# A change to a kernel

A Trainium2 kernel in Tile. Each change is traced through the code before it is run; then its result is given, and at the end why.

## The inputs

From the reference program:

~~~python
D_MODEL = 1024
BATCH = 1
SEQ = 512
DEPTH = 2
GRID_W = 64
CTX_LEN = 256
HEAD_DIM = 64
H_ATT = 6
H_KV = 2
H_RET = 4
H_SSD = 6
SSD_GROUPS = 2
SSD_STATE = 128
SSD_CONV = 5
D_ATT = H_ATT * HEAD_DIM
D_KV = H_KV * HEAD_DIM
D_RET = H_RET * HEAD_DIM
D_SSD = H_SSD * HEAD_DIM
D_XBC = D_SSD + 2 * SSD_GROUPS * SSD_STATE
D_MIX = D_ATT + D_RET + D_SSD
D_FF = 4 * D_MODEL
IN_SPLITS = (D_ATT, D_KV, D_KV, D_RET, D_RET, D_RET, D_RET, D_SSD, D_XBC, 2 * H_SSD)
D_IN = sum(IN_SPLITS)
Q_BLOCK = 128
CHUNK = 128
ROPE_THETA = 10000.0
EPS = 1e-6
F32 = jnp.float32
kernel_name = 'hybrid_parallel_heads_dit_block'
_first_inputs = setup_inputs
_narrow_inputs = setup_inputs
~~~

The reference program's inputs, by name, type and shape:

~~~text
x: float32 [1, 512, 1024]
c: float32 [1, 1024]
ctx: float32 [1, 256, 1024]
c_ctx: float32 [1024]
w_mod: float32 [2, 1024, 6144]
b_mod: float32 [2, 6144]
norm_g: float32 [2, 4, 1024]
w_in: float32 [2, 1024, 2956]
w_out: float32 [2, 1024, 1024]
q_norm_g: float32 [2, 64]
k_norm_g: float32 [2, 64]
ret_decay_logit: float32 [2, 2, 4]
ret_gn_g: float32 [2, 256]
ret_gn_b: float32 [2, 256]
ssd_conv_w: float32 [2, 5, 896]
ssd_conv_b: float32 [2, 896]
ssd_dt_bias: float32 [2, 2, 6]
ssd_a_log: float32 [2, 2, 6]
ssd_d: float32 [2, 6]
ssd_norm_g: float32 [2, 384]
w_ff1: float32 [2, 1024, 4096]
w_ff2: float32 [2, 4096, 1024]
~~~

## The kernel

This version passes the check below. Parts that the changes do not touch are left out, as marked.

~~~python
from contextlib import ExitStack
import numpy as np
import concourse.bass as bass
import concourse.tile as tile
from concourse import mybir
from concourse._compat import with_exitstack
F32 = mybir.dt.float32
F32R = mybir.dt.float32r
F16 = mybir.dt.float16
I32 = mybir.dt.int32
BF16 = mybir.dt.bfloat16
AF = mybir.ActivationFunctionType
ALU = mybir.AluOpType
AX = mybir.AxisListType
PSUM = bass.MemoryType.PSUM
DRAM = bass.MemoryType.DRAM
D = 1024
SEQ = 512
CTX = 256
TOK = SEQ + CTX
DEPTH = 2
KC = D // 128
FF = 4 * D
GRID_W = 64
THETA = 10000.0
EPS = 1e-6
C_ID, C_TU, C_TL, C_COS, C_SIN, C_END = 0, 128, 256, 384, 640, 896
REL = 256
QA, KA, VA, QR, KR, VR, GR, Z0, XBC, DT0 = 0, 384, 512, 640, 896, 1152, 1408, 1664, 2048, 2944
R_B, R_G, R_CW, R_CB, R_SG, R_END = 0, 48, 80, 115, 122, 125
P_QG, P_KG, P_DTB, P_AL, P_RD, P_SD, P_END = 0, 64, 128, 140, 152, 160, 166
# ... lines 32 to 52 left out
def bc(ap, axis, n):
    a = ap.unsqueeze(axis)
    shape = list(a.shape)
    shape[axis] = n
    return a.broadcast_to(shape)
def run(gen, n=99):
    for _ in range(n):
        if next(gen, 0) == 0:
            break
# ... lines 62 to 91 left out
):
    nc = tc.nc
    V, S, G, T = nc.vector, nc.scalar, nc.gpsimd, nc.tensor
    def dump(name, ap):
        if dbg is not None and name in dbg:
            nc.sync.dma_start(dbg[name], ap)
    cp = ctx.enter_context(tc.tile_pool(name="cp", bufs=1))
    sm = ctx.enter_context(tc.tile_pool(name="sm", bufs=2))
    wp = ctx.enter_context(tc.tile_pool(name="wp", bufs=1))
    pp = ctx.enter_context(tc.tile_pool(name="pp", bufs=2, space=PSUM))
    dp = ctx.enter_context(tc.tile_pool(name="dp", bufs=1, space=DRAM))
    def pA(shape, name):
        return pp.tile(shape, F32, tag="pa", name=name)
    def pB(shape, name):
        return pp.tile(shape, F32, tag="pb", name=name)
    def pC(shape, name):
        return pp.tile(shape, F32, tag="pc", name=name)
    ident = cp.tile([128, 128], F32, name="ident")
    nc.sync.dma_start(ident, cst_d[:, C_ID : C_ID + 128])
    sel = cp.tile([128, 4], F32, name="sel")
# ... lines 112 to 115 left out
    for n in (2, 4):
        grp[n] = cp.tile([128, n], F32, name=f"grp{n}")
# ... lines 118 to 120 left out
    epsc = cp.tile([128, 1], F32, name="epsc")
    G.memset(epsc, EPS)
    onehot = cp.tile([128, 12], F32R, name="onehot")
    V.tensor_tensor(onehot, ident[:, 0:12], ident[:, 32:44], ALU.add)
    def transpose(o, i):
        T.transpose(o, i, ident[: i.shape[0], : i.shape[0]])
    def rsqrt(y, xin, n, use):
        h = sm.tile([128, n], F32, tag=f"rh_{use}", name="rq_h", bufs=2 if use in ("x", "qk") else 1)
        t = sm.tile([128, n], F32, tag=f"rt_{use}", name="rq_t", bufs=2 if use in ("x", "qk") else 1)
        i = t.bitcast(I32)
        V.tensor_single_scalar(i, xin.bitcast(I32), 1, ALU.arith_shift_right)
        V.tensor_scalar(y.bitcast(I32), i, -1.0, float(0x5F3759DF), ALU.mult, ALU.add)
        V.tensor_scalar(h, xin, -0.5, None, ALU.mult)
        for _ in range(3):
            if n == 1:
                V.scalar_tensor_tensor(t, y, h, y, ALU.mult, ALU.mult)
            else:
                V.tensor_tensor(t, y, y, ALU.mult)
                V.tensor_tensor(t, t, h, ALU.mult)
            V.scalar_tensor_tensor(y, t, 1.5, y, ALU.add, ALU.mult)
    def rsqrt_mean(y, ssum, use, D=D, n=1):
        h = sm.tile([128, n], F32, tag=f"mh_{use}", name="rm_h", bufs=3 if n == 1 else 1)
        t = sm.tile([128, n], F32, tag=f"mt_{use}", name="rm_t", bufs=3 if n == 1 else 1)
        S.activation(t, ssum, AF.Sqrt, scale=1.0 / D, bias=epsc)
        V.tensor_scalar(h, ssum, -0.5 / D, -0.5 * EPS, ALU.mult, ALU.add)
        V.reciprocal(y, t)
        if n == 1:
            V.scalar_tensor_tensor(t, y, h, y, ALU.mult, ALU.mult)
        else:
            V.tensor_tensor(t, y, y, ALU.mult)
            V.tensor_tensor(t, t, h, ALU.mult)
        V.scalar_tensor_tensor(y, t, 1.5, y, ALU.add, ALU.mult)
    def softplus(y, xin, n):
        e = sm.tile([128, n], F32, tag="sp_e", name="sp_e", bufs=1)
        s = sm.tile([128, n], F32, tag="sp_s", name="sp_s", bufs=1)
        q = sm.tile([128, n], F32, tag="sp_q", name="sp_q", bufs=1)
# ... lines 157 to 168 left out
    def wraw(src, shape, name):
        r = wp.tile([128, 1024], F32, tag="wr", name=f"wr_{name}", bufs=3)
        v = r[:, : shape[1] * shape[2]].rearrange("p (a b) -> p a b", a=shape[1])
        for s_ap, c0, n0 in src:
            nc.sync.dma_start(v[:, :, c0 : c0 + n0], s_ap)
        return v
    def wunit(src, shape, name, lo_eng=None, pool=None):
        h = (pool or wp).tile([128, 2144 if pool is None else 2048], F32R, tag="wh", name=f"wh_{name}", bufs=2 if name[:2] == "o1" and pool else 1 if pool else 3)
        l = (pool or wp).tile([128, 2144 if pool is None else 2048], F32R, tag="wl", name=f"wl_{name}", bufs=2 if name[:2] == "o1" and pool else 1 if pool else 3)
# ... lines 178 to 187 left out
    def wcols(w, k0, cols):
        return lambda a0, an: [(krows(w, k0 + a0, an, c, n), o, n) for c, o, n in cols]
    def krows(w, k0, kn, c0, cn):
        return w[k0 * 128 : (k0 + kn) * 128, c0 : c0 + cn].rearrange("(k p) n -> p k n", p=128)
    crow = sm.tile([R_END, 128], F32, tag="prow", name="crow", bufs=1)[0:16]
# ... lines 193 to 196 left out
    craw = sm.tile([128, 16], F32, tag="craw", name="craw")
    cth = sm.tile([128, 16], F32, tag="cth", name="cth")
    S.activation(craw, cps, AF.Copy, scale=0.5)
    S.activation(cth, craw, AF.Tanh)
    csil = cp.tile([128, KC, 2], F32, name="csil")
    V.scalar_tensor_tensor(csil.rearrange("p k v -> p v k"), cth.rearrange("p (v k) -> p v k", v=2), 1.0,
                           craw.rearrange("p (v k) -> p v k", v=2), ALU.add, ALU.mult)
    chl = cp.tile([128, KC, 4], F32R, name="chl")
    V.tensor_copy(chl[:, :, 0:4:2], csil)
    V.tensor_tensor(chl[:, :, 1:4:2], csil, chl[:, :, 0:4:2].bitcast(F32), ALU.subtract)
    grow = [dp.tile([2, 2, D], F32, name=f"grow{l}") for l in range(DEPTH)]
    pcol = [cp.tile([128, R_END], F32, name=f"pcol{l}") for l in range(DEPTH)]
    abc = [cp.tile([128, 4, KC, 2], F32, name=f"abc{l}") for l in range(DEPTH)]
    def load_pcol(l):
        r = sm.tile([R_END, 128], F32, tag="prow", name=f"prow{l}", bufs=1)
# ... lines 212 to 224 left out
    def mod_cols(l, sec, q, nrow):
# ... lines 226 to 233 left out
        t = sm.tile([128, 2, 4], F32, tag="mc_t", name=f"mc{l}_{sec}")
# ... lines 235 to 239 left out
        else:
            u = sm.tile([128, 4, 4], F32, tag="mc_u", name=f"mu{l}_{sec}")
# ... lines 242 to 251 left out
        else:
# ... lines 253 to 255 left out
            r = sm.tile([R_END, 128], F32, tag="prow", name=f"grow{l}_{sec}", bufs=1)[:8]
# ... lines 257 to 260 left out
    def mod_exact(l, sec, raw, row):
        q = pB([2, 512], f"mq{l}_{sec}")
        for k in range(KC):
            v = raw(f"m{l}_{sec}_{k}")
            nc.sync.dma_start(v, w_mod[l, k * 128 : (k + 1) * 128, sec * 512 : (sec + 1) * 512])
            T.matmul(q, csil[:, k, :], v, start=k == 0, stop=k == KC - 1)
            yield
        r = row([2, 512], f"mr{l}_{sec}")
        S.activation(r, q, AF.Copy)
        mod_cols(l, sec, r, 2)
    def mod_whole(l, sec, row):
        q = pB([2, 512], f"mq{l}_{sec}")
        for u in range(4):
            r = wraw(wcols(w_mod[l], 0, [(sec * 512, 0, 512)])(2 * u, 2), (128, 2, 512), f"m{l}_{sec}_{u}")
            for k in range(2):
                T.matmul(q, csil[:, 2 * u + k, :], r[:, k], start=u + k == 0, stop=u + k == 4)
            if u == 3:
                r = row([2, 512], f"mr{l}_{sec}")
                S.activation(r, q, AF.Copy)
            yield
        mod_cols(l, sec, r, 2)
# ... lines 282 to 318 left out
    def cond_cols(n):
        m = 128 // n
        K = D // m
        r = sm.tile([R_END, 128], F32, tag="prow", name="crow_g", bufs=1)
# ... lines 323 to 327 left out
        a = sm.tile([128, 2 * K], F32, tag=f"cg_a{n}", name="cg_a", bufs=1)
        t = sm.tile([128, 2 * K], F32, tag="cg_t", name="cg_t", bufs=1)
        S.activation(a, q, AF.Copy, scale=0.5)
# ... lines 331 to 333 left out
    def mod_groups(secs, acc, cs):
        n = len(secs)
        m = 128 // n
        for k in range(D // m):
            if k % 2 == 0:
                r2 = wp.tile([128, 1024], F32, tag="wr", name=f"wr_mg{secs[0][0]}_{secs[0][1]}_{k}", bufs=3).rearrange(
# ... lines 340 to 355 left out
        r = sm.tile([128, 2, 4, n], F32, tag="mg_r", name=f"mg{secs[0][0]}_{secs[0][1]}", bufs=1)
# ... lines 357 to 360 left out
    def gate_row(pool, l, which, stream):
        g = pool.tile([128, D], F32, tag="gate", name=f"gr{l}{which}{stream}")
        nc.sync.dma_start(g, grow[l][which, stream].partition_broadcast(128))
        return g
    def norm_stat(src, junk, root=True):
        ss = sm.tile([128, 1], F32, tag="nss", name="nss", bufs=3)
        rs = sm.tile([128, 1], F32, tag="nrs", name="nrs", bufs=3)
        S.activation(junk, src, AF.Square, accum_out=ss)
        if root:
            rsqrt_mean(rs, ss, "n")
            return rs
        V.tensor_scalar(ss, ss, 1.0 / D, EPS, ALU.mult, ALU.add)
        rsqrt(rs, ss, 1, "x")
        return rs
    def modulate(q, xv, tt, l, which, hT, lo_eng=None, ks=(0, KC), cut=KC // 2):
        st = 0 if tt < 4 else 1
        for k in range(*ks):
            A = abc[l][:, 2 * which, k, st : st + 1]
            B = abc[l][:, 2 * which + 1, k, st : st + 1]
# ... lines 380 to 387 left out
    def norm_tile(src, xh, tt, l, which, hT, lo_eng=None, half_bank=None):
        rs = norm_stat(src, xh)
        S.activation(xh, src, AF.Copy, scale=rs)
        if half_bank:
            q = [half_bank([128, 4, 128], f"nps{j}") for j in range(2)]
            q = [q[k // 4][:, k % 4, :] for k in range(KC)]
        else:
            q = pA([128, KC, 128], "nps")
            q = [q[:, k, :] for k in range(KC)]
        for k in range(KC):
            transpose(q[k], xh[:, k * 128 : (k + 1) * 128])
        modulate(q, xh.rearrange("p (k t) -> p k t", k=KC), tt, l, which, hT, lo_eng)
    def mm3(o, a, b, first, last):
        T.matmul(o, a[0], b[0], start=first, stop=False)
        T.matmul(o, a[0], b[1], start=False, stop=False)
        T.matmul(o, a[1], b[0], start=False, stop=last)
    xmid = [dp.tile([TOK, D], F32, name=f"xmid{l}") for l in range(DEPTH)]
    xend = dp.tile([TOK, D], F32, name="xend")
    def rows(ap, tt):
        return ap[tt * 128 : (tt + 1) * 128, :]
    def x_in(l, tt):
        if l == 0:
            return rows(x[0], tt) if tt < 4 else rows(xctx[0], tt - 4)
        return rows(xend, tt)
    def tiles(pool, name, n=6):
        return (pool.tile([128, n, KC, 128], F32R, tag="bigh", name=f"{name}_h"),
                pool.tile([128, n, KC, 128], F32R, tag="bigl", name=f"{name}_l"))
    def big(pool, name, ntok=TOK):
        return (pool.tile([128, KC, ntok], F32R, tag="bigh", name=f"{name}_h"),
                pool.tile([128, KC, ntok], F32R, tag="bigl", name=f"{name}_l"))
    def kv_unit(l):
        return wunit(wcols(w_in[l], 0, [(KA, 0, 256), (DT0, 256, 12)]), (128, 8, 268), f"kv{l}")
    def xbc_unit(l, js, eng=None):
        n = 128 * len(js)
        return wunit(wcols(w_in[l], 0, [(XBC + js[0] * 128, 0, n)]), (128, 8, n), f"xbc{l}{js[0]}", eng)
    def mixers(l, mp, hT, alloc_mix, kvw=None):
        wc = l < DEPTH - 1
        NQ = 6 if wc else 4
        NT = NQ * 128
        t3 = lambda shape, name, dt=F32: mp.tile(shape, dt, tag="t3", name=f"{name}{l}", bufs=4)
        u3 = lambda shape, name, dt=F32: mp.tile(shape, dt, tag="u3", name=f"{name}{l}", bufs=6)
        n9 = lambda shape, name, dt=F32: mp.tile(shape, dt, tag="n9", name=f"{name}{l}", bufs=2)
        m6 = lambda shape, name, dt=F32: mp.tile(shape, dt, tag="m6", name=f"{name}{l}", bufs=3)
        s1 = lambda shape, name, dt=F32: mp.tile(shape, dt, tag="s1", name=f"{name}{l}", bufs=3)
        par = pars[l]
        cst = mp.tile([128, C_END - C_TU], F32, tag="cst", name=f"cst{l}")
# ... lines 434 to 438 left out
        rel = mp.tile([128, REL], F32, tag="rel", name=f"rel{l}")
        nc.sync.dma_start(rel, rel_d)
        qad = dp.tile([TOK, 384], F32, name=f"qad{l}")
        kad = dp.tile([TOK, 128], F32, name=f"kad{l}")
        vad = dp.tile([TOK, 128], F32, name=f"vad{l}")
        qrd = dp.tile([TOK, 256], F32, name=f"qrd{l}")
        krd = dp.tile([TOK, 256], F32, name=f"krd{l}")
        vrd = dp.tile([TOK, 256], F32, name=f"vrd{l}")
        sgd = dp.tile([TOK, 256], F32, name=f"sgd{l}")
        szd = dp.tile([TOK, 384], F32, name=f"szd{l}")
        ssdd = dp.tile([TOK, 384], F32, name=f"ssdd{l}")
        attd = dp.tile([384, TOK], F32, name=f"attd{l}")
        tv = lambda d, n=6: d[0 : n * 128].rearrange("(t p) c -> p t c", p=128)
        v3 = lambda ap: ap.rearrange("p (h d) -> p h d", d=64)
        v4 = lambda ap: ap.rearrange("p (h x d) -> p h x d", x=2, d=32)
        hh, hl = hT
        def tm_group(name, n, cols, nt, consume, banks=(pB,), us=None):
            us = us or [wunit(wcols(w_in[l], 4 * u, cols), (128, 4, n), f"{name}{l}{u}", G if name == "qa" else None) for u in range(2)]
            for tt in range(nt):
                q = banks[tt % len(banks)]([128, 512], f"{name}p{l}{tt}")
                for k in range(KC):
                    u, i = divmod(k, KC // len(us))
                    mm3(q[:, :n], (hh[:, tt, k, :], hl[:, tt, k, :]), (us[u][0][:, i, :], us[u][1][:, i, :]), k == 0, k == KC - 1)
                consume(tt, q)
                yield
        def stage(n, name):
            return mp.tile([128, 512], F32, tag="st", name=f"st_{name}{l}", bufs=3)[:, :n]
        def rope(st, t, nh):
            t2 = s1([128, 384], "rp")[:, : nh * 64]
            sv = sinv[:, t].rearrange("p (x d) -> p x d", x=2)
            G.tensor_tensor(v4(t2)[:, :, :, 0:16], v4(st)[:, :, :, 16:32], bc(sv[:, :, 0:16], 1, nh), ALU.mult)
            G.tensor_tensor(v4(t2)[:, :, :, 16:32], v4(st)[:, :, :, 0:16], bc(sv[:, :, 16:32], 1, nh), ALU.mult)
            G.tensor_tensor(v3(st), v3(st), bc(cosv[:, t], 1, nh), ALU.mult)
            G.tensor_tensor(st, st, t2, ALU.add)
        def qk_norm(q, st, t, nh, goff, ms=None):
            n = nh * 64
            late = ms is not None
            if not late:
                ms = sm.tile([128, 8], F32, tag="qk_m", name="qk_m")[:, :nh]
                rs = sm.tile([128, 8], F32, tag="qk_r", name="qk_r")[:, :nh]
# ... lines 479 to 489 left out
        dtr = cp.tile([128, 6, 12], F32, tag="dtr", name=f"dtr{l}")
        kvr = {}
        kvt = m6([128, 6, 256], "kvt")
        def c_kv(t, q):
            if t % 3 == 0 and l == 0:
                kvr[t // 3] = kvt[:, t : t + 3, :]
            elif t % 3 == 0:
                kvr[t // 3] = wp.tile([128, D], F32, tag="wr", name=f"kvr{l}{t}", bufs=3)[:, 0:768].rearrange(
                    "p (t c) -> p t c", t=3)
            S.activation(kvr[t // 3][:, t % 3, :], q[:, 0:256], AF.Copy)
            V.tensor_tensor(dtr[:, t, :], q[:, 256:268], par[:, P_DTB : P_DTB + 12], ALU.add)
# ... lines 501 to 505 left out
        def kv_post():
            for i in range(2):
# ... lines 508 to 511 left out
                ms = sm.tile([128, 3, 2], F32, tag="km", name=f"km{l}{i}")
                rs = sm.tile([128, 3, 2], F32, tag="kr", name=f"kr{l}{i}")
# ... lines 514 to 524 left out
        def mod_secs(*secs):
            if l == 0:
                for s in secs:
                    yield from (mod_whole if s in (6,7,8,9,) else mod_split)(0, s, lambda shape, name: mp.tile([128, 512], F32, tag="fcol", name=name)[: shape[0]])
        def chain(*gens):
            for g in gens:
                yield from g
        mods_gen = mod_secs(*range(4, 10))
        dtv = mp.tile([128, 6, 12], F32, tag="dtv", name=f"dtv{l}")
        la = mp.tile([128, 6, 12], F32, tag="la", name=f"la{l}")
        fcol = mp.tile([128, 512], F32, tag="fcol", name=f"fcol{l}")[:, :384].rearrange("p (t c) -> p t c", t=6)
        wst = mp.tile([128, 6, 12], F32, tag="wst", name=f"wst{l}")
        dec = mp.tile([128, 6, 12], F32, tag="dec", name=f"dec{l}")
        expf = mp.tile([128, 6, 12], F32, tag="expf", name=f"expf{l}")
        ncol = mp.tile([128, 6, 12], F32, tag="ncol", name=f"ncol{l}")
        frow = u3([128, TOK], "frow", F32R)
        def decays():
            softplus(dtv.rearrange("p a b -> p (a b)"), dtr.rearrange("p a b -> p (a b)"), 72)
            ea = sm.tile([128, 12], F32, tag="ea", name=f"ea{l}")
# ... lines 544 to 567 left out
        BT, CT = {}, {}
# ... lines 569 to 608 left out
        for js in ((3, 4), (5, 6), (0, 1), (2,)):
            h, lo = kvw[1] if js[0] == 3 and len(kvw) > 1 else xbc_unit(l, js)
            for i, j in enumerate(js):
# ... lines 612 to 615 left out
                if j == 5:
                    decays()
        y_tok = n9([128, 6, 384], "y_tok")
        gfb = {}
        def ssd_mask(g):
            q = pA([128, 6, 128], f"G{l}{g}")
            for t in range(NQ):
                T.matmul(q[:, t, :], BT[g][:, tcol(t) : tcol(t) + 128], CT[g][:, tcol(t) : tcol(t) + 128], start=True, stop=True)
            gfb[g] = m6([128, 2, 6, 128], f"gfb{g}")
            V.tensor_tensor(gfb[g][:, 0, :NQ], q[:, :NQ], bc(triu, 1, NQ), ALU.mult)
            V.tensor_tensor(gfb[g][:, 1, :NQ], q[:, :NQ], gfb[g][:, 0, :NQ], ALU.subtract)
        mats = {}
        def ssd_head_a(h):
            g = h // 3
            gf = gfb[g]
            a = t3([128, 6, 128], f"a{h}")
            for d in range(2):
                r = 6 * d + h
                qf = pA([128, 6, 128], f"F{l}{h}{d}")
                qv = qf.rearrange("p a b -> p (a b)")
                oh = onehot[:, r : r + 1].broadcast_to([128, 128])
                T.matmul(qv[:, 0:512], oh, frow[:, 0:512], start=True, stop=True)
                if wc:
                    T.matmul(qv[:, 512:768], oh, frow[:, 512:768], start=True, stop=True)
                for t in range(NQ):
                    if d == 0:
                        S.activation(a[:, t, :], qf[:, t, :], AF.Identity, bias=ncol[:, t, r : r + 1])
                    else:
                        V.scalar_tensor_tensor(a[:, t, :], qf[:, t, :], ncol[:, t, r : r + 1], a[:, t, :], ALU.add, ALU.min)
            S.activation(a[:, :NQ], a[:, :NQ], AF.Exp)
            tb = t3([128, 6, 128], f"tb{h}")
            G.tensor_tensor(tb[:, :NQ], gf[:, 1, :NQ], bc(dtv[:, :NQ, 6 + h], 2, 128), ALU.mult)
            for t in range(NQ):
                V.scalar_tensor_tensor(tb[:, t, :], gf[:, 0, t, :], dtv[:, t, h : h + 1], tb[:, t, :], ALU.mult, ALU.add)
            G.tensor_tensor(tb[:, :NQ], tb[:, :NQ], a[:, :NQ], ALU.mult)
            mats[h] = tb
        def ssd_head_b(h):
            o = 64 * (h % 2)
            xc = slice((h // 2) * 128, (h // 2 + 1) * 128)
            for t0, t1 in ((0, 4), (4, 6))[: 2 if wc else 1]:
                q = pC([128, t1 - t0, 128], f"yi{l}{h}{t0}")
                for t in range(t0, t1):
                    T.matmul(q[:, t - t0, :], mats[h][:, t, :], xs_tok[:, t, xc], start=True, stop=True)
                yv = y_tok[:, t0:t1, h * 64 : (h + 1) * 64]
                V.tensor_tensor(yv, yv, q[:, :, o : o + 64], ALU.add)
        sst = [mp.tile([128, 6, 64], F32, tag=f"S{d}", name=f"S{l}{d}") for d in range(2)]
        orders = ([4, 5, 0, 1, 2, 3], [5, 4, 3, 2, 1, 0])
        def ssd_state(i):
            for d in range(2):
# ... lines 665 to 668 left out
                if i < 5:
                    vw = s1([128, 6, 64], "vw")
                    V.tensor_tensor(vw, v3(xs_tok[:, t]), bc(wst[:, t, hs], 2, 64), ALU.mult)
                if i > 0 and (wc or t < 4):
                    q = pC([128, 6, 64], f"in{l}{d}{i}")
                    for g in range(2):
                        T.matmul(f2(q[:, 3 * g : 3 * g + 3, :]), CT[g][:, tcol(t) : tcol(t) + 128],
                                 f2(st[:, 3 * g : 3 * g + 3, :]), start=True, stop=True)
                    yv = v3(y_tok[:, t])
                    for h in range(6):
                        V.scalar_tensor_tensor(yv[:, h, :], q[:, h, :], expf[:, t, 6 * d + h : 6 * d + h + 1], yv[:, h, :],
                                               ALU.mult, ALU.add)
                if i < 5:
                    q = pC([128, 6, 64], f"ds{l}{d}{i}")
                    for g in range(2):
                        T.matmul(f2(q[:, 3 * g : 3 * g + 3, :]), b_tok[:, t, g * 128 : (g + 1) * 128],
# ... lines 685 to 691 left out
        qss = mp.tile([128, 6, 6], F32, tag="qss", name=f"qss{l}")
        qrs = mp.tile([128, 6, 6], F32, tag="qrs", name=f"qrs{l}")
        G.memset(qss, 1.0)
        def c_qa(t, q):
            st = stage(384, f"qa{t}")
            qk_norm(q[:, 0:384], st, t, 6, P_QG, qss[:, t, :])
            nc.sync.dma_start(tv(qad)[:, t, :], st)
        def c_krv(t, q):
            st = stage(512, f"krv{t}")
            S.activation(st, q, AF.Copy)
            if t < 4:
                rope(st[:, 0:256], t, 4)
            nc.sync.dma_start(tv(krd)[:, t, :], st[:, 0:256])
            nc.sync.dma_start(tv(vrd)[:, t, :], st[:, 256:512])
        def c_qg(t, q):
            st = stage(512, f"qg{t}")
            th = s1([128, 384], f"th{t}")[:, 0:256]
            S.activation(st[:, 0:256], q[:, 0:256], AF.Copy)
            S.activation(th, q[:, 256:512], AF.Tanh, scale=0.5)
            S.activation(st[:, 256:512], q[:, 256:512], AF.Copy, scale=0.5)
            V.scalar_tensor_tensor(st[:, 256:512], th, 1.0, st[:, 256:512], ALU.add, ALU.mult)
            nc.sync.dma_start(tv(sgd)[:, t, :], st[:, 256:512])
            if t < 4:
                rope(st[:, 0:256], t, 4)
            nc.sync.dma_start(tv(qrd)[:, t, :], st[:, 0:256])
        def c_z(t, q):
            st = stage(384, f"zt{t}")
            hz = s1([128, 384], f"zh{t}")
            S.activation(st, q[:, 0:384], AF.Tanh, scale=0.5)
            S.activation(hz, q[:, 0:384], AF.Copy, scale=0.5)
            V.scalar_tensor_tensor(st, st, 1.0, hz, ALU.add, ALU.mult)
            nc.sync.dma_start(tv(szd)[:, t, :], st)
        fill = chain(tm_group("qa", 384, [(QA, 0, 384)], NQ, c_qa), tm_group("z", 384, [(Z0, 0, 384)], NQ, c_z))
        ssd_mask(0)
        ssd_head_a(0)
        ssd_mask(1)
        nf = [1, 1, 1, 1, 1, 1, 1, 1, 1, 1, 1, 1] if wc else [1, 1, 1, 1, 1, 1, 1, 1, 1, 1, 1, 1]
        for h in range(6):
            run(fill, nf[2 * h])
            if h < 5:
                ssd_head_a(h + 1)
            run(fill, nf[2 * h + 1])
            ssd_state(h)
            if h == 0:
                for t in range(NQ):
                    (G, V)[t % 2].tensor_tensor(v3(y_tok[:, t]), v3(xs_tok[:, t]), bc(par[:, P_SD : P_SD + 6], 2, 64), ALU.mult)
            ssd_head_b(h)
        run(fill)
        ssq = sm.tile([128, 6], F32, tag="ssq", name=f"ssq{l}")
        rq = sm.tile([128, 6], F32, tag="rqs", name=f"rqs{l}")
        G.memset(ssq, 1.0)
        for t in range(NQ):
            sz = s1([128, 384], f"sz{t}")
            nc.sync.dma_start(sz, tv(szd)[:, t, :])
            yv = y_tok[:, t, :]
            G.tensor_tensor(yv, yv, sz, ALU.mult)
            S.activation(sz, yv, AF.Square, accum_out=ssq[:, t : t + 1])
        V.tensor_scalar(ssq, ssq, 1.0 / 384, EPS, ALU.mult, ALU.add)
        rsqrt(rq, ssq, 6, "ssd")
        for t in range(NQ):
            S.activation(y_tok[:, t, :], y_tok[:, t, :], AF.Copy, scale=rq[:, t : t + 1])
        nc.sync.dma_start(tv(ssdd, NQ), y_tok[:, :NQ, :])
        def dup_T(d, h, nt, nm):
            dd = t3([128, 6, 2, 64], f"dd{nm}")
            for j in range(2):
                nc.sync.dma_start(dd[:, :nt, j, :], tv(d, nt)[:, :, h * 64 : (h + 1) * 64])
            q = pA([128, TOK], f"dT{nm}{l}")
            for t in range(nt):
                transpose(q[:, t * 128 : (t + 1) * 128], dd[:, t].rearrange("p a b -> p (a b)"))
            return q[:, : nt * 128]
        def stack_k(d, h, nm):
            q = dup_T(d, h, 6, f"k{nm}")
            k1 = u3([128, TOK], f"k1{nm}", F32R)
            S.activation(k1, q, AF.Copy, scale=0.125)
            V.scalar_tensor_tensor(k1[64:128], q[64:128], 0.125, k1[64:128].bitcast(F32), ALU.mult, ALU.subtract)
            return k1
        def split_q(d, h, nm):
            q = dup_T(d, h, NQ, f"q{nm}")
            qh = u3([128, TOK], f"qh{nm}", F32R)
            ql = u3([128, TOK], f"ql{nm}", F32R)
            S.activation(qh[:, :NT], q, AF.Copy)
            V.tensor_tensor(ql[:, :NT], q, qh[:, :NT].bitcast(F32), ALU.subtract)
            return qh, ql
        vraw = t3([128, 6, 128], "vraw")
        nc.sync.dma_start(vraw, tv(vad))
        vat = n9([128, 6, 2, 128], "vat", F32R)
        vr4 = vraw.rearrange("p t (h d) -> p t h d", d=64)
# ... lines 779 to 781 left out
        qsv = qss.rearrange("p a b -> p (a b)")
        V.tensor_scalar(qsv, qsv, 1.0 / 64, EPS, ALU.mult, ALU.add)
        rsqrt(qrs.rearrange("p a b -> p (a b)"), qsv, 36, "qa")
        def att_prep(h):
            if h % 3 == 0:
                ak[h // 3] = stack_k(kad, h // 3, f"a{h // 3}")
            aq[h] = split_q(qad, h, f"a{h}")
        def att_head(h):
            hk = h // 3
            k1 = ak[hk]
            qh, ql = aq[h]
            den = sm.tile([128, 6], F32, tag="den", name=f"den{l}{h}")
            mx = sm.tile([128, 6], F32, tag="mx", name=f"mx{l}{h}")
            odd = h % 2
            main, other = (slice(64, 128), slice(0, 64)) if odd else (slice(0, 64), slice(64, 128))
            for tp in range(NQ // 2):
                k0, nk = (0, 6) if tp < 2 else (4, 2)
                PT = [m6([128, 2, 3, 256], f"PT{h}{tp}{i}", F32R) for i in range(2 if nk == 6 else 1)]
                for t in (2 * tp, 2 * tp + 1):
                    qc = slice(t * 128, (t + 1) * 128)
                    q = pA([128, nk * 128], f"s{l}{h}{t}")
                    for b0 in range(0, nk * 128, 512):
                        b1 = min(b0 + 512, nk * 128)
                        kk = k1[:, k0 * 128 + b0 : k0 * 128 + b1]
                        T.matmul(q[:, b0:b1], qh[:, qc], kk, start=True, stop=False)
                        T.matmul(q[:, b0:b1], ql[:, qc], kk, start=False, stop=True)
                    V.tensor_reduce(mx[:, t : t + 1], q, AX.X, ALU.max, negate=True)
                    p = t3([128, nk, 128], f"P{h}{t}")
                    pf = p.rearrange("p a b -> p (a b)")
                    V.tensor_tensor(mx[:, t : t + 1], mx[:, t : t + 1], qrs[:, t, h : h + 1], ALU.mult)
                    S.activation(pf, q, AF.Exp, bias=mx[:, t : t + 1], scale=qrs[:, t, h : h + 1], accum_out=den[:, t : t + 1])
                    V.reciprocal(den[:, t : t + 1], den[:, t : t + 1])
                    if t % 2:
                        S.activation(pf, pf, AF.Copy, scale=den[:, t : t + 1])
                    else:
                        V.tensor_scalar(pf, pf, den[:, t : t + 1], None, ALU.mult)
                    dc = slice((t % 2) * 128, (t % 2 + 1) * 128)
                    for i in range(len(PT)):
                        n = min(nk, 3)
                        q2 = pC([128, n, 128], f"pt{l}{h}{t}{i}")
                        for kt in range(n):
                            transpose(q2[:, kt, :], p[:, 3 * i + kt, :])
                        S.activation(PT[i][:, 0, :n, dc], q2, AF.Copy)
                        V.tensor_tensor(PT[i][:, 1, :n, dc], q2, PT[i][:, 0, :n, dc].bitcast(F32), ALU.subtract)
                o = pC([128, 256], f"pv{l}{h}{tp}")
                for kt in range(nk):
                    for j in range(2):
                        T.matmul(o, vat[:, k0 + kt, hk, :], PT[kt // 3][:, j, kt % 3, :], start=kt == 0 and j == 0,
                                 stop=kt == nk - 1 and j == 1)
                f = s1([128, 256], f"fo{h}{tp}")[main]
                S.activation(f, o[other], AF.Copy)
                V.tensor_tensor(f, f, o[main], ALU.add)
                nc.sync.dma_start(attd[h * 64 : (h + 1) * 64, tp * 256 : (tp + 1) * 256], f)
                yield
        lg = sm.tile([128, 8], F32, tag="lg", name=f"lg{l}")
        ng = sm.tile([128, 8], F32, tag="ng", name=f"ng{l}")
        nlg = sm.tile([128, 8], F32, tag="nlg", name=f"nlg{l}")
        lgc = sm.tile([128, 4], F32, tag="lgc", name=f"lgc{l}", bufs=1)
        g128 = sm.tile([128, 4], F32, tag="g128", name=f"g128{l}", bufs=1)
        kwt = sm.tile([128, 4, 2], F32, tag="kwt", name=f"kwt{l}", bufs=1)
# ... lines 842 to 845 left out
        V.tensor_copy(lgc[64:128], lg[64:128, 4:8])
        S.activation(g128, lgc, AF.Exp, scale=128.0)
        V.tensor_scalar(kwt[:, :, 0], lg[:, 0:4], rel[:, 127:128], None, ALU.mult)
        V.tensor_scalar(kwt[:, :, 1], nlg[:, 4:8], rel[:, 0:1], None, ALU.mult)
# ... lines 850 to 852 left out
        def ret_decay(h):
            W = n9([128, 2304], f"W{h}")
            V.tensor_scalar(W[:, 256:384], rel[:, 0:128], nlg[:, 4 + h : 5 + h], None, ALU.mult)
            V.scalar_tensor_tensor(W[:, 0:128], rel[:, 0:128], lg[:, h : h + 1], W[:, 256:384], ALU.mult, ALU.min)
            S.activation(W[:, 0:128], W[:, 0:128], AF.Exp)
            S.activation(W[:, 128:256], rel[:, 128:256], AF.Exp, scale=lgc[:, h : h + 1])
            rw[h] = W
        def ret_prep(h):
            W = rw[h]
            dup = [t3([128, 6, 2, 64], f"dd{i}r{h}") for i in "kq"]
            for dd, d, nt in ((dup[0], krd, 6), (dup[1], qrd, NQ)):
                for j in range(2):
                    nc.sync.dma_start(dd[:, :nt, j, :], tv(d, nt)[:, :, h * 64 : (h + 1) * 64])
            kw = W[:, 1152:1920].rearrange("p (t x d) -> p t x d", t=6, x=2)
            G.tensor_tensor(kw, dup[0], bc(bc(kwt[:, h], 1, 6), 3, 64), ALU.mult)
# ... lines 868 to 874 left out
            q2 = u3([128, TOK], f"q2{h}")
            S.activation(kT[:, :NT], ps[0][0:64, :NT], AF.Copy, scale=0.125)
            S.activation(qT[:, :NT], ps[1][0:64, :NT], AF.Copy)
            t128 = lambda ap: ap[:, :NT].rearrange("p (t c) -> p t c", c=128)
# ... lines 879 to 881 left out
        def ret_head(h):
            kT, kw = rk[h]
            qT, q2 = rqq[h]
            W = rw[h]
# ... lines 886 to 889 left out
            R = W[:, 384:1152].rearrange("p (t c) -> p t c", t=6)
            for t0, t1 in ((0, 4), (4, 6))[: 2 if wc else 1]:
                q = pC([128, t1 - t0, 128], f"rs{l}{h}{t0}")
                for t in range(t0, t1):
                    ts = slice(t * 128, (t + 1) * 128)
                    T.matmul(q[:, t - t0], kT[:, ts], qT[:, ts], start=True, stop=True)
                V.tensor_tensor(R[:, t0:t1], q, bc(W[:, 0:128], 1, t1 - t0), ALU.mult)
            ds = pC([128, 6, 64], f"rd{l}{h}")
            for t in range(6):
                T.matmul(ds[:, t], kw[:, t].rearrange("p a b -> p (a b)"), v[:, t], start=True, stop=True)
            yield
            st = mp.tile([128, 6, 64], F32, tag=f"S{h % 2}", name=f"rst{l}{h}")
# ... lines 902 to 911 left out
            yield
            y = pB([128, 6, 64], f"ry{l}{h}")
            for t in range(NQ):
                T.matmul(y[:, t], R[:, t], v[:, t], start=True, stop=False)
# ... lines 916 to 919 left out
            var = sm.tile([128, 6], F32, tag="var", name=f"var{l}{h}")[:, :NQ]
            rs = sm.tile([128, 6], F32, tag="grs", name=f"grs{l}{h}")[:, :NQ]
            S.activation(sq, y[:, :NQ], AF.Square)
            V.tensor_reduce(var, sq, AX.X, ALU.add)
            if True and h == 3:
                rsqrt_mean(rs, var, "gn", 64, NQ)
            else:
                V.tensor_scalar(var, var, 1.0 / 64, EPS, ALU.mult, ALU.add)
                rsqrt(rs, var, NQ, "gn")
            d = ry[pr][:, :NQ, h % 2, :]
            V.tensor_tensor(d, y[:, :NQ], bc(rs, 2, 64), ALU.mult)
# ... lines 931 to 934 left out
        def ret_gain(h):
            hs = slice(h * 64, (h + 1) * 64)
            gb = s1([128, 2, 64], f"gb{h}")
            for i, ap in enumerate((ret_gn_g[l], ret_gn_b[l])):
                nc.sync.dma_start(gb[:, i], ap[hs].partition_broadcast(128))
            a, b = (ryt[h % 2][:, c : c + 384].rearrange("p (t d) -> p t d", d=64)[:, :NQ] for c in (768, 1152))
            nc.sync.dma_start(a, tv(sgd, NQ)[:, :, hs])
            G.tensor_tensor(b, a, bc(gb[:, 1], 1, NQ), ALU.mult)
            G.tensor_tensor(a, a, bc(gb[:, 0], 1, NQ), ALU.mult)
            gs[h] = (a, b)
        def centre_v(h):
            v = vrr[:, :, h * 64 : (h + 1) * 64]
            mu = sm.tile([128, 6], F32, tag="mu", name=f"mu{l}{h}")
            V.tensor_reduce(mu, v, AX.X, ALU.add)
            V.tensor_scalar(mu, mu, 1.0 / 64, None, ALU.mult)
            V.tensor_tensor(v, v, bc(mu, 2, 64), ALU.subtract)
        def put(kc, q, scale=None, lo_eng=None):
            hi = mh[:, kc, :NT]
            S.activation(hi, q, AF.Copy, scale=1.0 if scale is None else scale)
            if scale is None:
                (lo_eng or V).tensor_tensor(ml[:, kc, :NT], q, hi.bitcast(F32), ALU.subtract)
            else:
                V.scalar_tensor_tensor(ml[:, kc, :NT], q, scale, hi.bitcast(F32), ALU.mult, ALU.subtract)
        def put_tok(kc, f):
            q = pA([128, TOK], f"sT{l}{kc}")
            for t in range(NQ):
                transpose(q[:, t * 128 : (t + 1) * 128], f[:, t, :])
            put(kc, q[:, :NT], None if kc < 5 else pcol[l][:, R_SG + kc - 5 : R_SG + kc - 4])
        def put_ssd(j):
            f = t3([128, 6, 128], f"fr{j}")
            nc.sync.dma_start(f[:, :NQ], tv(ssdd, NQ)[:, :, j * 128 : (j + 1) * 128])
            put_tok(5 + j, f)
        def put_att(j):
            f = t3([128, TOK], f"fa{j}")
            nc.sync.dma_start(f[:, :NT], attd[j * 128 : (j + 1) * 128, :NT])
            put(j, f[:, :NT], None, G)
        fill = chain(tm_group("krv", 512, [(KR, 0, 512)], 6, c_krv, (pB, pC)),
                     tm_group("qg", 512, [(QR, 0, 256), (GR, 256, 256)], NQ, c_qg), mods_gen)
        att_prep(0)
        for h in range(6):
            if h < 5:
                att_prep(h + 1)
            else:
                ret_decay(0)
            for _ in att_head(h):
                run(fill, 1)
        mixT = alloc_mix()
        mh, ml = mixT
        vrr = m6([128, 6, 256], "vrr")
        nc.sync.dma_start(vrr, tv(vrd))
        ret_prep(0)
        centre_v(0)
# ... lines 987 to 990 left out
        for h in range(4):
            if h == (3, 2)[l] and l in (0,1,):
                wpre = wout_units(l, (0,))
            if h == (3, 3)[l] and wpre:
                wo = wout_begin(l, mixT, wpre, 6)
            if h < 3:
                ret_decay(h + 1)
                ret_prep(h + 1)
                centre_v(h + 1)
            for i, _ in enumerate(ret_head(h)):
                run(fill, 5)
                if i == 1:
                    ret_gain(h)
                if i in (0,2) and puts:
                    puts.pop(0)()
                run(wo, 2)
        run(fill)
        run(wo)
        return mixT, wpre
    WO_ORDER = [5, 6, 7, 0, 1, 2, 3, 4]
    def wout_unit(l, half, u, pool=None):
        return wunit(wcols(w_out[l], 4 * u, [(half * 512, 0, 512)]), (128, 4, 512), f"o{l}{half}{u}", None, pool)
    def wout_units(l, halves):
        us = {(half, u): wout_unit(l, half, u) for half in halves for u in ((1, 0) if half == 0 else (1,))}
        return us, [None, None], [0, 0]
    def wout_part(mixT, us, q, half, k, cols, first, last):
        mh, ml = mixT
        h, lo = us[half, k // 4]
        mm3(q, (mh[:, k, cols], ml[:, k, cols]), (h[:, k % 4, :], lo[:, k % 4, :]), first, last)
    def wout_begin(l, mixT, pre, n):
        us, q, done = pre
        for i in range(n):
            half, j = divmod(i, 6)
            if i == 0:
                t = pA([128, 2, 512], f"op{l}0")
                q[:] = [t[:, 0], t[:, 1]]
            wout_part(mixT, us, q[half], half, WO_ORDER[j], slice(0, 128), j == 0, False)
            done[half] = j + 1
            yield
    def wout_phase(l, cpool, mixT, h2T):
        NQ = 6 if l < DEPTH - 1 else 4
        mixT, wpre = mixT
        us, q0, done = wpre or ({}, [None, None], [0, 0])
        for half in range(2):
            for u in (1, 0):
                if (half, u) not in us:
                    us[half, u] = wout_unit(l, half, u, cpool if half == 1 and (u == 0 or l == 1) else None)
        for tt in range(NQ):
            cols = slice(tt * 128, (tt + 1) * 128)
# ... lines 1040 to 1043 left out
            for half in range(2):
                d = done[half] if tt == 0 else 0
                q.append(q0[half] if tt == 0 and q0[0] is not None else (pB, pC)[tt % 2]([128, 512], f"op{l}{half}{tt}"))
                for i in range(d, KC):
                    wout_part(mixT, us, q[half], half, WO_ORDER[i], cols, i == 0, i == KC - 1)
            last = tt == NQ - 1
            if last:
                pre = ff_begin(l, h2T)
            sandwich(cpool, q, g1, x_in(l, tt), rows(xmid[l], tt), tt, l, 1, h2T, V, 2, pC if last else None)
        for i in range(2, len(pre[1])):
            ff1_part(pre[1][i], h2T, pre[0][i // 2], i % 2, 0, 256)
        return pre
    def sandwich(pool, o, gate, xsrc, xdst, tt, nl, nwhich, hT, eng, bufs=2, half_bank=None, geng=None):
        xt = pool.tile([128, D], F32, tag="xt", name="xt", bufs=bufs)
        t = pool.tile([128, D], F32, tag="tt", name="tt", bufs=bufs)
        nc.sync.dma_start(xt, xsrc)
        geng = geng or V
        junk = pool.tile([128, 512], F32, tag="junk", name="junk", bufs=2)
        ss = sm.tile([128, 2], F32, tag="oss", name="oss", bufs=3)
        rs = sm.tile([128, 1], F32, tag="ors", name="ors", bufs=3)
        hv = (slice(0, 512), slice(512, 1024))
        for j in range(2):
            S.activation(junk, o[j], AF.Square, accum_out=ss[:, j : j + 1])
        for j in range(2):
            geng.tensor_tensor(t[:, hv[j]], o[j], gate[:, hv[j]], ALU.mult)
        V.tensor_tensor(ss[:, 0:1], ss[:, 0:1], ss[:, 1:2], ALU.add)
        rsqrt_mean(rs, ss[:, 0:1], "o")
        for cs in hv if hT is None and tt == SEQ // 128 - 1 else (slice(0, D),):
            V.scalar_tensor_tensor(xt[:, cs], t[:, cs], rs, xt[:, cs], ALU.mult, ALU.add)
            nc.sync.dma_start(xdst[:, cs], xt[:, cs])
        if hT is not None:
            norm_tile(xt, t, tt, nl, nwhich, hT, eng, half_bank)
    def load_w1(l, b, v, eng=None):
        return wunit(wcols(w_ff1[l], 0, [(b * 512 + v * 256, 0, 256)]), (128, 8, 256), f"f{l}{b}{v}", eng)
    def ff1_part(q, h2T, w, fc, t0, t1):
        hh, hl = h2T
        wh, wl = w
        fs = slice(fc * 128, (fc + 1) * 128)
        ts = slice(t0 // 128, t1 // 128)
        qv = q[:, t0:t1].rearrange("p (t c) -> p t c", c=128)
        for k in range(KC):
            mm3(qv, (wh[:, k, fs], wl[:, k, fs]), (hh[:, ts, k, :], hl[:, ts, k, :]), k == 0, k == KC - 1)
# ... lines 1086 to 1098 left out
    def ff_phase(l, fp, h2T, pre, alloc_next):
        wc = l < DEPTH - 1
        NQ = 6 if wc else 4
        NT = NQ * 128
        kvw = []
        acc = [fp.tile([128, D], F32, tag="acc", name=f"acc{l}{t}", bufs=NQ) for t in range(NQ)]
        NB = FF // 512
        w1, qpre = pre
        secs = [[(0, 10), (0, 11)]] + [[(1, s + i) for i in range(4)] for s in range(0, 12, 4)] if wc else []
        ga = lambda m, s: fp.tile([128, 2, 512], F32, tag="ga", name=f"ga{m}_{s}", bufs=2)
        cs = {n: cond_cols(n) for n in (2, 4)} if wc else None
        mods_gen = (y for s in secs for y in mod_groups(s, ga(*s[0]), cs[len(s)]))
        for b in range(NB):
# ... lines 1112 to 1114 left out
            for v in range(2):
                w = (w1[v] if v < len(w1) else load_w1(l, 0, 1)) if b == 0 else w1 if v == 0 else load_w1(l, b, 1)
                for fc in range(2):
# ... lines 1118 to 1125 left out
                    uh = fp.tile([128, NT], F32R, tag="uh", name=f"uh{l}", bufs=4)
                    ul = fp.tile([128, NT], F32R, tag="ul", name=f"ul{l}", bufs=4)
                    r = fp.tile([128, D], F32, tag="xt", name=f"r{l}", bufs=3)[:, :NT]
# ... lines 1129 to 1138 left out
            def ff2(tt, fpart):
                cols = slice(tt * 128, (tt + 1) * 128)
                if tt not in qs:
                    qs[tt] = [P([128, 512], f"f2{l}{b}{tt}{half}") for half, P in enumerate((pB, pC))]
                for half in range(2):
                    ns = slice(half * 512, (half + 1) * 512)
                    for f in fpart:
                        mm3(qs[tt][half], (uu[f][0][:, cols], uu[f][1][:, cols]),
                            (w2[f // 2][0][:, f % 2, ns], w2[f // 2][1][:, f % 2, ns]), f == 0, f == 3)
# ... lines 1148 to 1176 left out
    def load_par(l):
        pars[l] = cp.tile([128, P_END], F32, tag="par", name=f"par{l}")
        for o, n, ap in (
            (P_QG, 64, q_norm_g[l]),
            (P_KG, 64, k_norm_g[l]),
            (P_DTB, 12, dt_bias[l].rearrange("a b -> (a b)")),
            (P_AL, 12, a_log[l].rearrange("a b -> (a b)")),
            (P_RD, 8, ret_decay[l].rearrange("a b -> (a b)")),
            (P_SD, 6, ssd_d[l]),
        ):
            nc.sync.dma_start(pars[l][:, o : o + n], ap.partition_broadcast(128))
    def start(mp, hT):
        raws = [lambda name, tag=tag, n=n: mp.tile([128, 776], F32, tag=tag, name=name, bufs=n)[:, :512]
                for tag, n in (("u3", 6), ("t3", 4))]
        acc = mp.tile([128, 1536], F32, tag="m6", name="acc_m", bufs=3)[:, :1024].rearrange("p (s n) -> p s n", s=2)
        def weave(a, b):
            for _ in a:
                next(b, None)
                yield
            yield from b
        row = lambda shape, name: mp.tile([128, 512], F32, tag="fcol", name=name)[: shape[0]]
        def gens():
            yield from mod_exact(0, 0, raws[0], row)
            yield from weave(mod_exact(0, 2, raws[0], row), mod_sums(0, 1, acc, raws[1]))
            yield from mod_exact(0, 3, raws[1], row)
        gemv = gens()
        kvw = []
        big9 = [mp.tile([128, 2304], F32, tag="n9", name=f"x9{i}", bufs=2) for i in range(2)]
        big6 = [mp.tile([128, 1536], F32, tag="m6", name=f"x6{i}", bufs=3) for i in range(2)]
        xT = [b[:, o : o + D] for b, o in ((big9[0], 0), (big9[0], D), (big9[1], 0), (big9[1], D), (big6[0], 0), (big6[1], 0))]
        ss = sm.tile([128, 6], F32, tag="xss", name="xss", bufs=1)
        rs = sm.tile([128, 6], F32, tag="xrs", name="xrs", bufs=1)
# ... lines 1209 to 1238 left out
    L = ExitStack()
    pa = L.enter_context(tc.tile_pool(name="pa", bufs=1))
    hT = tiles(pa, "h0")
    with tc.tile_pool(name="m0", bufs=1, side="right") as mp:
# ... lines 1243 to 1245 left out
    R = ExitStack()
    pr = R.enter_context(tc.tile_pool(name="pr", bufs=1, side="right"))
    h2T = tiles(pr, "h20")
    with tc.tile_pool(name="c0", bufs=1) as cpool:
# ... lines 1250 to 1253 left out
    with tc.tile_pool(name="f0", bufs=1) as fp:
        hT, kvw = ff_phase(0, fp, h2T, pre, lambda: tiles(pr, "h1"))
    dump("h1", hT[0].bitcast(F32))
    with tc.tile_pool(name="m1", bufs=1) as mp:
        mixT = mixers(1, mp, hT, lambda: big(pr, "mix1", SEQ), kvw)
    dump("mix1", mixT[0][0].bitcast(F32))
    L = ExitStack()
    pa = L.enter_context(tc.tile_pool(name="pa1", bufs=1))
    h2T = tiles(pa, "h21", 4)
    with tc.tile_pool(name="c1", bufs=1) as cpool:
        pre = wout_phase(1, cpool, mixT, h2T)
    R.close()
    with tc.tile_pool(name="f1", bufs=1, side="right") as fp:
        ff_phase(1, fp, h2T, pre, None)
    L.close()
_INS = ["x", "c", "ctx", "c_ctx", "w_mod", "b_mod", "norm_g", "w_in", "w_out", "q_norm_g", "k_norm_g",
        "ret_decay_logit", "ret_gn_g", "ret_gn_b", "ssd_conv_w", "ssd_conv_b", "ssd_dt_bias", "ssd_a_log",
        "ssd_d", "ssd_norm_g", "w_ff1", "w_ff2"]
def kernel(**inputs):
# ... lines 1273 to 1279 left out
    aps = [nc.dram_tensor(n, a.shape, mybir.dt.from_np(a.dtype), kind="ExternalInput").ap() for n, a in arrays.items()]
    o = nc.dram_tensor("out_0_dram", (1, SEQ, D), F32, kind="ExternalOutput").ap()
# ... lines 1282 to 1286 left out
~~~

## The check

Each version is built for the chip and then run in the instruction-level simulator with its race detector on. The run must end, and the outputs must be finite and agree with the reference within bounds. A version can fail by a data race, a semaphore race, a deadlock, NaN or inf, wrong values, a read of memory that it has not written, or a refusal by the build. The simulator fills memory that was never written with NaN and refuses most reads of bytes that still belong to an earlier tile. Tile gives a tile its slot at its first write; tiles of one tag take their slots in the order in which the code first writes them, while other ready work may be reordered; a deadlock over slots is found when the kernel is built.

## Change 1, to the kernel above

~~~diff
--- before.py
+++ after.py
@@ -721,7 +721,9 @@
             S.activation(hz, q[:, 0:384], AF.Copy, scale=0.5)
             V.scalar_tensor_tensor(st, st, 1.0, hz, ALU.add, ALU.mult)
             nc.sync.dma_start(tv(szd)[:, t, :], st)
-        fill = chain(tm_group("qa", 384, [(QA, 0, 384)], NQ, c_qa), tm_group("z", 384, [(Z0, 0, 384)], NQ, c_z))
+        krv = tm_group("krv", 512, [(KR, 0, 512)], 6, c_krv)
+        z = tm_group("z", 384, [(Z0, 0, 384)], NQ, c_z)
+        fill = chain(tm_group("qa", 384, [(QA, 0, 384)], NQ, c_qa), z if l == 0 else (next(krv) for _ in range(3)))
         ssd_mask(0)
         ssd_head_a(0)
         ssd_mask(1)
@@ -737,20 +739,23 @@
                     (G, V)[t % 2].tensor_tensor(v3(y_tok[:, t]), v3(xs_tok[:, t]), bc(par[:, P_SD : P_SD + 6], 2, 64), ALU.mult)
             ssd_head_b(h)
         run(fill)
-        ssq = sm.tile([128, 6], F32, tag="ssq", name=f"ssq{l}")
-        rq = sm.tile([128, 6], F32, tag="rqs", name=f"rqs{l}")
-        G.memset(ssq, 1.0)
-        for t in range(NQ):
-            sz = s1([128, 384], f"sz{t}")
-            nc.sync.dma_start(sz, tv(szd)[:, t, :])
-            yv = y_tok[:, t, :]
-            G.tensor_tensor(yv, yv, sz, ALU.mult)
-            S.activation(sz, yv, AF.Square, accum_out=ssq[:, t : t + 1])
-        V.tensor_scalar(ssq, ssq, 1.0 / 384, EPS, ALU.mult, ALU.add)
-        rsqrt(rq, ssq, 6, "ssd")
-        for t in range(NQ):
-            S.activation(y_tok[:, t, :], y_tok[:, t, :], AF.Copy, scale=rq[:, t : t + 1])
-        nc.sync.dma_start(tv(ssdd, NQ), y_tok[:, :NQ, :])
+        def ssd_gate():
+            ssq = sm.tile([128, 6], F32, tag="ssq", name=f"ssq{l}")
+            rq = sm.tile([128, 6], F32, tag="rqs", name=f"rqs{l}")
+            G.memset(ssq, 1.0)
+            for t in range(NQ):
+                sz = s1([128, 384], f"sz{t}")
+                nc.sync.dma_start(sz, tv(szd)[:, t, :])
+                yv = y_tok[:, t, :]
+                G.tensor_tensor(yv, yv, sz, ALU.mult)
+                S.activation(sz, yv, AF.Square, accum_out=ssq[:, t : t + 1])
+            V.tensor_scalar(ssq, ssq, 1.0 / 384, EPS, ALU.mult, ALU.add)
+            rsqrt(rq, ssq, 6, "ssd")
+            for t in range(NQ):
+                S.activation(y_tok[:, t, :], y_tok[:, t, :], AF.Copy, scale=rq[:, t : t + 1])
+            nc.sync.dma_start(tv(ssdd, NQ), y_tok[:, :NQ, :])
+        if l == 0:
+            ssd_gate()
         def dup_T(d, h, nt, nm):
             dd = t3([128, 6, 2, 64], f"dd{nm}")
             for j in range(2):
@@ -968,16 +973,18 @@
             f = t3([128, TOK], f"fa{j}")
             nc.sync.dma_start(f[:, :NT], attd[j * 128 : (j + 1) * 128, :NT])
             put(j, f[:, :NT], None, G)
-        fill = chain(tm_group("krv", 512, [(KR, 0, 512)], 6, c_krv, (pB, pC)),
-                     tm_group("qg", 512, [(QR, 0, 256), (GR, 256, 256)], NQ, c_qg), mods_gen)
+        qg = tm_group("qg", 512, [(QR, 0, 256), (GR, 256, 256)], NQ, c_qg)
+        fill = chain(krv, qg, mods_gen) if l == 0 else chain(z, krv, qg)
         att_prep(0)
         for h in range(6):
             if h < 5:
                 att_prep(h + 1)
             else:
                 ret_decay(0)
-            for _ in att_head(h):
+            for i, _ in enumerate(att_head(h)):
                 run(fill, 1)
+                if l and h * 2 + i == 5:
+                    ssd_gate()
         mixT = alloc_mix()
         mh, ml = mixT
         vrr = m6([128, 6, 256], "vrr")
~~~

### Trace

1. The diff, hunk by hunk.
 - Hunk 1: `krv` and `z` become named generators. `krv` now uses the default `banks=(pB,)`. The first `fill` is qa then z at l == 0, and qa then three steps of `krv` at l == 1. Tags: wh/wl (3 slots each), pb, st, s1; DRAM krd, vrd, szd.
 - Hunk 2: the gating block becomes `ssd_gate()`, called in place only at l == 0. It touches ssq, rqs, s1, y_tok (tag n9), szd and ssdd.
 - Hunk 3: the second `fill` is `chain(krv, qg, mods_gen)` at l == 0 and `chain(z, krv, qg)` at l == 1. The att loop gets an index, and `ssd_gate()` runs at l == 1 when `h * 2 + i == 5`.

2. Does the generator expression work with `run`? `(next(krv) for _ in range(3))` yields the value of `next(krv)`, which is None from the bare `yield` in `tm_group`. `run` breaks only on `next(gen, 0) == 0`, and None is not 0. `krv` has 6 trips, so three `next` calls never raise StopIteration. `krv` is bound before the expression runs and is not rebound. Python-level control is sound.

3. Trip counts at l == 1, where NQ = 4. The first fill gives 4 qa steps and 3 krv steps, 7 in total. The head loop calls `run(fill, 1)` twelve times and `run(fill)` empties the rest. So `krv` is suspended after tt = 2, with tt = 3, 4, 5 outstanding. The second fill gives z 4 + krv 3 + qg 4 = 11 steps. `att_head` yields NQ // 2 = 2 times a head, 12 in all, and calls `run(fill, 1)` each time. All work is emitted.

4. Is szd written before the delayed gate reads it? `h * 2 + i == 5` is h = 2, i = 1, the sixth att step. The fill of that step has already run, so z tt 0..3 are emitted at steps 1 to 4 and krv tt 3, 4 at steps 5 and 6. `nc.sync.dma_start(tv(szd)[:, t, :], st)` therefore precedes `nc.sync.dma_start(sz, tv(szd)[:, t, :])` in code for all four t, and Tile tracks that dependency. Closed by the emission order.

5. Does y_tok outlive its slot? Tag n9 has 2 slots. After y_tok the next n9 tiles printed are `vat`, then `W0` at h == 5, when `ret_decay(0)` is called. `vat` needs the slot of the tile before y_tok; `W0` needs y_tok's slot or `vat`'s. y_tok's last access is the ssdd DMA in `ssd_gate`, emitted at h == 2 and so before `W0`. The order of first writes alone makes no cycle here. ssdd is read by `put_ssd`, whose scheduling lines are left out; the printed second loop starts after h = 5.

6. At l == 0, is `krv` safe with only pB? Its first `next` comes in the second fill, so krv0 and krv1 are allocated there and consumed in six adjacent trips, followed by qg. Two pb slots alternate, each freed by the copy in `c_krv`. Nothing is suspended with live weights. Closed.

7. What does the suspended `krv` hold at l == 1? The body of `tm_group` runs at the first `next`: `us = us or [wunit(..., (128, 4, n), ...) for u in range(2)]`. The visible head of `wunit` allocates one wh and one wl tile per call, with `bufs=... 1 if pool else 3`; pool is None, so 3 slots. Order of wh tiles at l == 1: qa0, qa1, krv0, krv1 in the first fill, then z0, z1 when z is first advanced at the first att step, then qg0, qg1.

8. Lifetimes by hand. Each trip runs k = 0..7 with `u, i = divmod(k, KC // len(us))`, so k 0..3 read unit 0 and k 4..7 read unit 1. krv0 and krv1 are read by trips tt = 0..5, so neither is released before the matmuls of tt = 5. qa0 and qa1 are released after qa tt = 3. With krv0 and krv1 holding two slots, z0 gets the third. z1 needs a fourth: it must wait for krv0, krv1 or z0. (The inner lines of `wunit` are left out; the allocation and slot count are in the printed lines.)

9. Can z0 be the one released? z0 is read by z tt = 0..3. z tt = 0 opens `zp10` in tag pb and needs z1 at k = 4..7 before its accumulation ends and `c_z` reads it. z tt = 1 opens `zp11`, the second pb slot, likewise stuck at k = 4. z tt = 2 needs a third pb slot, but `pp` has bufs=2 and both are held by unfinished tiles. So z0 cannot be released without z1.

10. Can the scheduler instead pull the outstanding krv trips ahead and free krv0 and krv1? Other ready work may be reordered, so PE program text alone does not forbid it. But krv tt = 3 writes `krvp13`, also tag pb, because this change gave `krv` only `(pB,)`. First writes of one tag keep code order, so `krvp13` comes after `zp10`, `zp11`, `zp12`, `zp13`. `zp12` needs `zp10` or `zp11` evacuated, which needs z1.

11. Could any other pb consumer or freed slot break this? At l == 1 the attention code uses pA and pC only, and `mods_gen` is empty and not in the chain. The earlier pb tiles, qa and krv tt = 0..2, are evacuated by `c_qa` and `c_krv` and are no help: freeing them is what hands the two slots to `zp10` and `zp11`. No other wh release is pending; anything older than krv0 has already given up its slot for z0 to exist.

12. The cycle is therefore: z1 waits for a wh slot (krv0 or krv1) → held until krv tt = 5 → krv tt = 3 waits for a pb slot behind `zp12` → `zp12` waits for `zp10` to be evacuated → `zp10` waits for z1. The same closes for the wl tag. It does not depend on timing.

13. Remaining places, briefly. `ssd_gate`'s s1 tiles are each written by a DMA and last read by Square, and are emitted between `fo` tiles in order; no further hazard appears on the printed lines. The G multiply touches SBUF tiles only, so the Trainium skill's PSUM rule, that GpSimd cannot access PSUM, is kept. No new SBUF tag or shape is added.

14. Weighing. Values, DRAM order and y_tok's lifetime close. The fault met first is the slot deadlock of steps 8 to 12 at l == 1: `krv` parked with two of three weight slots while z needs two. It is certain on every schedule, because tag order fixes both wh and pb. The forecast is a deadlock over slots, found when the kernel is built.

Verdict before the run: it deadlocks (chance of passing: 4 in 100).

### Result

The version deadlocked.

~~~text
DeadlockException: Deadlock detected!
Tile wh_z11_11369 (needed by I-11373, InstActivation from kernel.py::185) is waiting for a slot of tag 'wh' of pool 'wp' (bufs=3); all of that tag's slots are held by wh_krv10_10847, wh_krv11_10857, wh_z10_11359.
Tile wr_qg10_2_12151 (needed by I-12152, InstDMACopy from kernel.py::173) is waiting for a slot of tag 'wr' of pool 'wp' (bufs=3); all of that tag's slots are held by wr_qg10_0_12146, wr_z11_0_11371, wr_z11_2_11375.
Tile zp12_11585 (needed by I-11586, InstMatmult from kernel.py::401) is waiting for a slot of tag 'pb' of pool 'pp' (bufs=2); all of that tag's slots are held by zp10_11379, zp11_11475.
Tile W01_12426 (needed by I-12430, InstActivation from kernel.py::863) is waiting for a slot of tag 'n9' of pool 'm1' (bufs=2); all of that tag's slots are held by vat1_11196, y_tok1_10544.
Tile pt1120_11629 (needed by I-11630, InstMatmult from kernel.py::126) is waiting for a slot of tag 'pc' of pool 'pp' (bufs=2); all of that tag's slots are held by pv101_11458, pv110_11568.
Tile P221_11846 (needed by I-11848, InstActivation from kernel.py::817) is waiting for a slot of tag 't3' of pool 'm1' (bufs=4); all of that tag's slots are held by P121_11624, P131_11647, P201_11747, P211_11770.
If the tiles on a line above must be live at the same time, raise bufs= for their tag or give some of them another tag.
  line 1289, in kernel: with tile.TileContext(nc) as tc:
~~~

## Trying a fix

Steps 7 to 12 found it: wh_z11_11369 waits on wh_krv10_10847, wh_krv11_10857 and wh_z10_11359 (bufs=3), and zp12_11585 on zp10_11379 and zp11_11475. A repair must finish the parked krv before z begins, with the gate still after z's last szd write.

~~~diff
--- before.py
+++ after.py
@@ -975,5 +975,5 @@
             put(j, f[:, :NT], None, G)
         qg = tm_group("qg", 512, [(QR, 0, 256), (GR, 256, 256)], NQ, c_qg)
-        fill = chain(krv, qg, mods_gen) if l == 0 else chain(z, krv, qg)
+        fill = chain(krv, qg, mods_gen) if l == 0 else chain(krv, z, qg)
         att_prep(0)
         for h in range(6):
@@ -984,5 +984,5 @@
             for i, _ in enumerate(att_head(h)):
                 run(fill, 1)
-                if l and h * 2 + i == 5:
+                if l and h * 2 + i == 6:
                     ssd_gate()
         mixT = alloc_mix()
~~~

At l == 1, krv trips 3 to 5 take attention steps 1 to 3, so both krv weight pairs can be released before z1 needs a slot. z takes steps 4 to 7, and the gate at index 6 follows step 7, so all four szd writes precede its reads. W0 comes later, at h == 5, so y_tok can still free its n9 slot. The new risk is the one-step-later gate among the s1 tiles; each has a short life, so a pass is likely. Chance of passing: 90 in 100.

The patched version passed the check.

The run confirms that the build finds no slot cycle and that values and races pass; the patched version was not run on a chip. It cures the fault. It gives up z as the first work of the attention fill, and the gate comes one step later. "A repair must finish the parked krv before z begins" is too strong for the ring itself: a fourth slot for both wh and wl would also break the ring, if SBUF had the room.

## Why change 1 failed

The deciding rule comes from the check's slot rule and `tm_group`: a tile keeps its slot until its last access, tiles of one tag are first written in code order, and weight units are built at the first `next` and read by every trip. Before the change, `chain` ran each group to its last trip before the next built its units, so no group's units stayed live through a whole later group.

On a chip. The build stops while the instructions are being ordered, so no program exists and nothing reaches a chip.

The trace in hindsight. Steps 7 to 12 decided it, and they hold: the message confirms the wh holders and the pb holders. Step 12's "The same closes for the wl tag" is not printed in the message. The n9 line agrees with step 5's slots, and fits a gate that is stuck behind z.

One clause is false and bears on nothing: step 13 says the `sz` tiles of `ssd_gate` are "last read by Square", but `S.activation(sz, yv, AF.Square, ...)` reads `yv` and writes `sz`, whose last read is the G multiply.

Step 8 rested partly on the left-out lines of `wunit` and said so; the result settles that doubt, since the wh tile itself waits. Step 5 left `put_ssd` open for the same reason, and the patched version passed with the gate one step later still.

To carry over. When a generator that allocates its weight tiles at the first `next` is suspended between fills, add its live tiles to those of the generator that runs meanwhile, and check the sum against the tag's `bufs` and whether the suspended trips share another tag behind the new ones.
